# A change to a kernel

A Trainium2 kernel in raw Bass. Each change is traced through the code before it is run; then its result is given, and at the end why.

## The inputs

From the reference program:

~~~python
D_MODEL = 1024
BATCH = 1
SEQ = 512
DEPTH = 2
N_MIXERS = 2
RWKV_HEAD_SIZE = 64
RWKV_HEADS = D_MODEL // RWKV_HEAD_SIZE
DECAY_LORA = 64
AAA_LORA = 64
GATE_LORA = 160
GN_EPS = 64e-5
N_SHIFT_BRANCHES = 6
POOL_WINDOWS = (2, 4, 8, 16)
POOL_GROUPS = 4
POOL_GROUP_WIDTH = D_MODEL // POOL_GROUPS
PEER_HEADS = 8
N_KEYS = 128
N_EXPERTS = N_KEYS * N_KEYS
PEER_TOPK = 16
PEER_DK = 256
PEER_DK_HALF = PEER_DK // 2
PEER_BLOCK = 128
ALPHA = (2 * DEPTH) ** 0.25
BETA = (8 * DEPTH) ** -0.25
LN_EPS = 1e-5
N_MOD = 6
kernel_name = 'hybrid_rwkv7_pool_peer_deepnorm_adaln'
_drawn_inputs = setup_inputs
def setup_inputs(seed: int = 0) -> dict:
    key = jax.random.key(seed)
    ks = list(jax.random.split(key, 32))
    D = D_MODEL
    n_rwkv = (DEPTH + 1) // 2
    n_pool = DEPTH // 2
    H, N = RWKV_HEADS, RWKV_HEAD_SIZE
    return {
        'x': _normal(ks[0], (BATCH, SEQ, D), 1.0),
        'c': _normal(ks[1], (BATCH, D), 1.0),
        'ada_w': _normal(ks[2], (DEPTH, D, N_MOD * D), D ** -0.5),
        'ada_b': _normal(ks[3], (DEPTH, N_MOD * D), 0.02),
        'ln_g': 1.0 + _normal(ks[4], (DEPTH, 2, D), 0.05),
        'ln_b': _normal(ks[5], (DEPTH, 2, D), 0.02),
        'rw_mu': jax.random.uniform(ks[6], (n_rwkv, N_SHIFT_BRANCHES, D), jnp.float32),
        'rw_w_rkv': _normal(ks[7], (n_rwkv, 3, D, D), D ** -0.5),
        'rw_w0': jax.random.uniform(ks[8], (n_rwkv, D), jnp.float32, -6.0, -1.0),
        'rw_w1': _normal(ks[9], (n_rwkv, D, DECAY_LORA), 0.5 * D ** -0.5),
        'rw_w2': _normal(ks[10], (n_rwkv, DECAY_LORA, D), 0.5 * DECAY_LORA ** -0.5),
        'rw_a0': _normal(ks[11], (n_rwkv, D), 0.1),
        'rw_a1': _normal(ks[12], (n_rwkv, D, AAA_LORA), D ** -0.5),
        'rw_a2': _normal(ks[13], (n_rwkv, AAA_LORA, D), AAA_LORA ** -0.5),
        'rw_g1': _normal(ks[14], (n_rwkv, D, GATE_LORA), D ** -0.5),
        'rw_g2': _normal(ks[15], (n_rwkv, GATE_LORA, D), GATE_LORA ** -0.5),
        'rw_k_k': 0.85 + _normal(ks[16], (n_rwkv, D), 0.05),
        'rw_k_a': 1.0 + _normal(ks[17], (n_rwkv, D), 0.05),
        'rw_r_k': _normal(ks[18], (n_rwkv, H, N), 0.1),
        'rw_lnx_g': 1.0 + _normal(ks[19], (n_rwkv, D), 0.05),
        'rw_lnx_b': _normal(ks[20], (n_rwkv, D), 0.02),
        'rw_w_o': _normal(ks[21], (n_rwkv, D, D), BETA * D ** -0.5),
        'pl_w_in': _normal(ks[22], (n_pool, D, D), D ** -0.5),
        'pl_w_grp': _normal(ks[23], (n_pool, POOL_GROUPS, POOL_GROUP_WIDTH, POOL_GROUP_WIDTH), POOL_GROUP_WIDTH ** -0.5),
        'pl_scale': 1.0 + _normal(ks[24], (n_pool, D), 0.1),
        'pl_w_out': _normal(ks[25], (n_pool, D, D), BETA * D ** -0.5),
        'pe_w_q': _normal(ks[26], (DEPTH, D, PEER_HEADS * PEER_DK), D ** -0.5),
        'pe_keys': _normal(ks[27], (DEPTH, PEER_HEADS, 2, N_KEYS, PEER_DK_HALF), PEER_DK_HALF ** -0.5),
        'pe_u': _normal(ks[28], (DEPTH, N_EXPERTS, D), D ** -0.5),
        'pe_v': _normal(ks[29], (DEPTH, N_EXPERTS, D), BETA),
    }
def setup_inputs(seed=0):
    import zlib
    import numpy as np
    out = dict(_drawn_inputs(seed))
    spreads = {}
    factors = {'rw_w1': 2.95, 'rw_w2': 3.056, 'rw_a0': 3.197, 'rw_lnx_g': 3.126, 'rw_lnx_b': 4.54}
    for name, (base, spread) in spreads.items():
        noise = np.random.default_rng([zlib.crc32(name.encode()), seed]).standard_normal(out[name].shape)
        drawn = base * np.exp(spread * noise) if base else spread * noise
        out[name] = __import__('jax').numpy.asarray(drawn.astype(out[name].dtype))
    for name, factor in factors.items():
        out[name] = (out[name] * factor).astype(out[name].dtype)
    return out
~~~

## The kernel

This version passes the check below. Parts that the changes do not touch are left out, as marked.

~~~python
from contextlib import ExitStack
import concourse.bass as bass
from concourse import mybir
F32 = mybir.dt.float32
F32R = mybir.dt.float32r
U32 = mybir.dt.uint32
BF16 = mybir.dt.bfloat16
ALU = mybir.AluOpType
ACT = mybir.ActivationFunctionType
AX = mybir.AxisListType
P = 128
HEAD = 64
TOPK = 16
POOL_WINDOWS = (2, 4, 8, 16)
DEPTH = 2
# ... lines 16 to 18 left out
N_MOD = 6
LOG_DECAY = -float(2.718281828459045 ** -0.5)
LOWEST = -3.0e38
class Chain:
    def __init__(self, eng, sem, per=0):
        self.eng, self.sem, self.per, self.base, self.n, self.turn = eng, sem, per, 0, 0, None
# ... lines 25 to 35 left out
    def enter(self, turn, first=0):
# ... lines 37 to 42 left out
def signals(nc, ctx, prefix, made, last):
    def sem(name):
        made.append(nc.alloc_semaphore(prefix + name))
        return made[-1]
    def end():
        nc.clear_and_free_semaphores(made)
        nc.all_engine_barrier()
    if last:
        ctx.callback(end)
    return sem
class Arena:
    def __init__(self, nc, prefix, offset, end):
        self.nc, self.prefix, self.offset, self.end = nc, prefix, offset, end
    def __call__(self, name, shape, dtype=F32):
# ... lines 57 to 65 left out
FIRST_MODS = 2
BESIDE_PRODUCTS = DEPTH * N_MOD - FIRST_MODS
AT_COND, AT_BIAS = 88, 96
COLS = AT_BIAS + DEPTH * N_MOD * 8
SCAN_LEVELS = 5
# ... lines 71 to 78 stand in the diff
def modulation(const, layer, which, KT, k):
    col = (layer * N_MOD + which) * KT + k
    return const["modT"][:, col:col + 1], const["modT"][:, col + KT:col + KT + 1]
def turn_ready(pe, const, x_sb, banks, ready_turned, ready_made):
    TT, KT = x_sb.shape[1], x_sb.shape[2] // P
# ... lines 84 to 89 left out
def modulate_ready(nc, act, const, layer, which, banks, hT, k, ready_turned, ready_made):
    S = hT.shape[2] - P
    shift, scale = modulation(const, layer, which, hT.shape[1], k)
# ... lines 93 to 95 left out
    return dict(w=[sem("head0_loaded"), sem("head1_loaded")], u=[sem(f"u{q}_loaded") for q in range(NU)])
# ... lines 97 to 102 left out
def turn_last(pe, const, x_sb, banks, x_turned):
    TT, KT = x_sb.shape[1], x_sb.shape[2] // P
    for k in range(KT):
        pe.transpose(banks[k][:, 0:P], x_sb[:, TT - 1, k * P:(k + 1) * P], const["ident"][:]).then_inc(x_turned, 1)
def modulate_last(nc, dve, const, layer, which, banks, hT, x_turned, h_made):
    KT, S = hT.shape[1], hT.shape[2]
    for k in range(KT):
# ... lines 110 to 116 stand in the diff
        D = KT * P
        TT = S // P
        HALF = D // 2
        DL, AL, GL = p["w1"].shape[1], p["a1"].shape[1], p["g1"].shape[1]
        GR = GL - P
        NH = D // HEAD
        modT, ones = const["modT"], const["ones"]
        cols = const["cols"]
        cond, biasT, raw = const["cond"], cols[:, AT_BIAS:COLS], const["mod_raw"]
        hT = arena("hT", [P, KT, S + 1])
        xs = arena("xs", [P, 2, KT, S])
# ... lines 128 to 130 left out
        tw, ta, tg = arena("tw", [DL + 1, S]), arena("ta", [P, S]), arena("tg", [P, 2, S])
        sq, sig, mu1 = arena("sq", [P, 2, S]), arena("sig", [P, KT]), arena("mu1", [P, 48])
        mod_acc, to_sum, bias1 = arena("mod_acc", [P, D]), arena("to_sum", [P, KT, NH]), arena("bias1", [P, 2 * KT])
        held = rw["held"]
        w1 = held[:, 0:KT * DL].rearrange("p (k e) -> p k e", e=DL)
        a1 = held[:, KT * DL:KT * (DL + AL)].rearrange("p (k e) -> p k e", e=AL)
# ... lines 137 to 149 left out
        raw_rows = sq[0:modT.shape[1], 0, 0:P]
        w2, a2, g2a, g2b = w[0][0:DL + 1, :], w[1], w[2], w[3]
        quarter = [slice(GR * q, GR * (q + 1)) for q in range(P // GR)]
        RING = 6
# ... lines 154 to 160 stand in the diff
        first_step, first_summed = sem("first_step"), sem("first_summed")
        raw_taken, shifts_made = sem("raw_taken"), sem("shifts")
        mod_loaded = [sem(f"mod{n}_loaded") for n in range(NM)]
        mod_used, mod_summed, raw_made = sem("mod_used"), sem("mod_summed"), sem("raw_made")
# ... lines 165 to 168 left out
        part_made, xs_made, product_done, evacuated = sem("part_made"), sem("xs_made"), sem("product_done"), sem("evacuated")
        ta_padded = sem("ta_padded")
        sq_made, norm_step, norm_max, norm_root = sem("sq"), sem("norm_step"), sem("norm_max"), sem("norm_root")
        R0, K0, V0 = 0, KT, 2 * KT
# ... lines 173 to 188 stand in the diff
                return n % NM, 16 * (n // NM + 1)
            return n % NG, 16 * (NV // NM + (n - NV) // NG + 1)
# ... lines 191 to 195 left out
        def _(sp):
# ... lines 197 to 204 left out
            def gather_mod(n):
                sp.wait_ge(mod_taken, n + 1)
                if n >= 2:
                    sp.wait_ge(mod_gathered[n % 2], 32 * (n // 2))
                for c in range(2):
                    sp.dma_start(mod_row[n * KT + c:n * KT + c + KT - 1:2],
                                 mod_out[n % 2][0:P:GR, c * P:(c + 1) * P]).then_inc(mod_gathered[n % 2], 16)
# ... lines 212 to 231 left out
            sp.wait_ge(product_done, V0)
            for k in range(KT - MORE, KT):
                load_w(2, k)
            sp.dma_start(w2[0:DL], p["w2"]).then_inc(low_loaded, 16)
# ... lines 236 to 248 stand in the diff
        def _(pool):
            nc.gpsimd.memset(ta[AL:P, :], 0.0).then_inc(ta_padded, 1)
            pool.wait_ge(first_step, KT * 6)
            for n in range(BESIDE_PRODUCTS * KT):
                ahead, slot = NM if n < NV else NG, mod_at(n)[0]
# ... lines 254 to 259 stand in the diff
            ch = Chain(dve, sem("dve"))
            v.memset(tw[DL:DL + 1, :], 1.0).then_inc(row_made, 1)
            v.memset(hT[:, :, 0:1], 0.0).then_inc(pad_made, 1)
            dve.wait_ge(sig_made, 1)
            v.tensor_tensor(cond[:], cols[:, AT_COND:AT_BIAS], sig[:], ALU.mult).then_inc(cond_made, 1)
            v.tensor_scalar(mu1[:], cols[:, 0:48], -1.0, 1.0, ALU.mult, ALU.add).then_inc(mu1_made, 1)
# ... lines 266 to 323 left out
            for i, n in enumerate(xs_order):
# ... lines 325 to 332 left out
                if n == 3:
                    n16 = rw["n16"]
                    dve.wait_ge(norm_step, KT)
                    v.tensor_scalar(n16[:], norm_bank[0:NH, :], 1e-24, None, ALU.max).then_inc(norm_max, 1)
                for _ in range(mods_after.get(n, 0) * KT):
# ... lines 338 to 344 stand in the diff
            v.tensor_tensor(raw[:], raw[:], biasT, ALU.add).then_inc(raw_made, 1)
            dve.wait_ge(raw_made, 1)
            ch(v.tensor_copy(modT[:, two:], raw[:, two:]))
            for layer in range(DEPTH):
                for n in (1, 4):
                    m = layer * N_MOD + n
                    if m >= FIRST_MODS:
                        of_m = modT[:, m * KT:(m + 1) * KT]
# ... lines 353 to 358 stand in the diff
            def sum_mod(n):
                pe.wait_ge(mod_used, KT * (n + 1))
                if n >= 1:
                    pe.wait_ge(mod_taken, n)
                for q in range(4):
                    mm = pe.matmul(mod_bank[quarter[q], QUARTER * (n % 2):QUARTER * (n % 2 + 1)], ones[:, 0:GR],
                                   mod_sum[n % 2][:, QUARTER * q:QUARTER * (q + 1)], start=True, stop=True, skip_group_check=True)
                mm.then_inc(mod_summed, 1)
# ... lines 367 to 373 left out
            def room(n):
                if n >= RING:
                    pe.wait_ge(evacuated, n - RING + 1)
                return ring[n % RING]
            def product(width, terms):
                n = count[0]
                out = room(n)[0:width, :]
                for j, (lhsT, rhs) in enumerate(terms):
                    mm = pe.matmul(out, lhsT, rhs, start=(j == 0), stop=(j == len(terms) - 1))
                mm.then_inc(product_done, 1)
                count[0] += 1
# ... lines 385 to 446 left out
            pe.wait_ge(evacuated, TW + 1)
            for half in range(2):
# ... lines 449 to 456 stand in the diff
                    mm = pe.matmul(out[q], g1[:, k, P:GL], xs[:, slot_of[5], k], start=(k == 0), stop=(k == KT - 1),
                                   skip_group_check=True)
            mm.then_inc(product_done, 1)
            count[0] += 1
            def gates(half):
                cs, at = slice(half * HALF, (half + 1) * HALF), (GA, GB)[half]
                for t in range(TT):
                    pe.matmul(room(at + t), tg[:, 0, t * P:(t + 1) * P], g2a[:, cs], start=True, stop=False, skip_group_check=True)
                for t in range(TT):
# ... lines 466 to 477 stand in the diff
                if m == 0:
                    for b in range(2):
                        pe.wait_ge(mod_gathered[b], 16 * BESIDE_PRODUCTS)
                    rows_in = BESIDE_PRODUCTS * KT
                    pe.wait_ge(mod_taken, BESIDE_PRODUCTS)
                    pe.transpose(mod_bank[:, 0:rows_in], mod_row, const["ident"][0:rows_in, 0:rows_in]).then_inc(mod_turned, 1)
                if m == KT // 2:
# ... lines 485 to 490 stand in the diff
            def take(n, out, func, width=P, bias=0.0):
                act.wait_ge(product_done, n + 1)
                nc.scalar.activation(out, ring[n % RING][0:width, :], func, bias=bias).then_inc(evacuated, 1)
            def take_v(j):
                half, t = divmod(j, TT)
                n = V0 + j if j < RING else V6 + j - RING
                take(n, rw["v"][:, t, half * HALF:(half + 1) * HALF], ACT.Copy)
            def take_mod(n):
                act.wait_ge(mod_summed, n + 1)
                if n >= 2:
                    act.wait_ge(mod_gathered[n % 2], 32 * (n // 2))
                nc.scalar.activation(mod_out[n % 2], mod_bank[:, QUARTER * (n % 2):QUARTER * (n % 2 + 1)],
                                     ACT.Copy).then_inc(mod_taken, 1)
            def take_gates(half):
                for t in range(TT):
                    take((GA, GB)[half] + t, rw["g"][:, t, half * HALF:(half + 1) * HALF], ACT.Copy)
# ... lines 507 to 512 left out
            for m in range(KT):
# ... lines 514 to 518 left out
                nc.scalar.activation(sq[:, m % 2], ring[(K0 + m) % RING], ACT.Square,
                                     scale=cols[:, 64 + m:65 + m]).then_inc(sq_made, 1)
# ... lines 521 to 528 left out
            for j in range(RING, KT):
                take_v(j)
            act.wait_ge(norm_max, 1)
            nc.scalar.activation(rw["n16"][:], rw["n16"][:], ACT.Sqrt).then_inc(norm_root, 1)
# ... lines 533 to 552 stand in the diff
        NH = D // HEAD
        RH = NH // 2
        RT = RH * HEAD // P
        STREAMS, SH = 2, RH // 2
# ... lines 557 to 563 stand in the diff
        held = scan_views(rw["held"])
        masks, pairs = held["masks"], held["pairs"]
        levels = held["levels"].rearrange("p (n q) -> p n q", q=H)
# ... lines 567 to 591 stand in the diff
        zb = [gB[:, s, 0:SH * H].rearrange("p (i q) -> p i q", q=H) for s in range(STREAMS)]
        cumB = [gB[:, 2 + m // 2, (P + 1) * (m % 2):(P + 1) * (m % 2 + 1)] for m in range(RT)]
        cum_pair = [gB[:, 2 + b, 0:2 * (P + 1)].rearrange("p (m q) -> p m q", q=P + 1) for b in range(RT // 2)]
# ... lines 595 to 603 stand in the diff
        z_done, zs_made = sem("z"), sem("zs")
        z6_done, z6_taken, x_done, x_taken = sem("z6"), sem("z6_taken"), sem("x"), sem("x_taken")
        nat_done, nat_taken = sem("nat"), sem("nat_taken")
        q_done, q_taken, u_done, u_taken = sem("q"), sem("q_taken"), sem("u"), sem("u_taken")
        y_done, ds_done, state_made = sem("y"), sem("ds"), sem("state")
        yc_made, sq_made, var_made, dev_made = sem("yc"), sem("sq"), sem("var"), sem("dev")
# ... lines 610 to 620 left out
        def finish_y(eng, ch, K):
# ... lines 622 to 628 left out
            eng.tensor_tensor(rw["g"][:, c, rd], rw["g"][:, c, rd], yc[:], ALU.mult).then_inc(y_finished, 1)
        @block.sync
        def _(sp):
            sp.dma_start(lnx_g[:], p["lnx_g"].partition_broadcast(P)).then_inc(rows_loaded, 16)
# ... lines 633 to 639 stand in the diff
        def _(pool):
            g = nc.gpsimd
# ... lines 642 to 655 stand in the diff
                                          ALU.mult, ALU.add)
                ins.then_inc(factor_made, 1)
                pool.wait_ge(factor_made, 2 * K + 1)
# ... lines 659 to 668 stand in the diff
                if K < ROUNDS - 1:
                    prepare_keys(K + 1)
                if K > 0:
                    pool.wait_ge(yc_made, K)
                    g.tensor_tensor(ysq[:], yc[:], yc[:], ALU.mult).then_inc(sq_made, 1)
# ... lines 674 to 676 left out
            for k in range(SPLIT_EARLY):
                pool.wait_ge(wo_rounded, k + 1)
                g.tensor_tensor(w_o["lo"][:, k], w_o["raw"][:, k], w_o["hi"][:, k].bitcast(F32), ALU.subtract).then_inc(wo_split, 1)
        @block.vector
# ... lines 681 to 698 stand in the diff
                ch(v.tensor_tensor(t1[:], t0[:], chunk("aT", K), ALU.mult))
            def make_stage(K):
                r, c, mine = where(K)
                dve.wait_ge(exps_made, 2 * K + 2)
                v.scalar_tensor_tensor(out=AR[:, mine, 0], in0=t0[:], scalar=-1.0, in1=AR[:, mine, 0], op0=ALU.mult, op1=ALU.mult)
                ch.send(v.tensor_tensor(BT[:, mine], t1[:], KS[:, mine], ALU.mult))
                v.tensor_tensor(AR[:, mine, 1], AR[:, mine, 1], chunk("rT", K), ALU.mult)
                dve.wait_ge(factor_made, 2 * K + 2)
                ch.wait()
                v.tensor_tensor(KS[:, mine], factor[:], KS[:, mine], ALU.mult).then_inc(stage_made, 1)
# ... lines 709 to 749 left out
            def round(K, coming, past):
# ... lines 751 to 758 left out
                for n in range(LV):
# ... lines 760 to 765 left out
                    if n == 1 and coming:
                        scale_keys(K + 1)
                        scale_products(K + 1)
                    if n == 4:
                        if coming:
# ... lines 771 to 779 stand in the diff
            K = ROUNDS - 1
            centre_y(K)
            take_variance(K)
# ... lines 783 to 786 left out
        def _(act):
            a = nc.scalar
# ... lines 789 to 795 stand in the diff
                if K >= 4:
                    act.wait_ge(state_made, K - 3)
                before, up_to = cum_pair[b][:, :, 0:P], cum_pair[b][:, :, 1:P + 1]
                a.activation(AR[:, of, 0], before, ACT.Exp, scale=LOG_DECAY, bias=up[:])
                a.activation(KS[:, of], up_to, ACT.Exp, scale=-LOG_DECAY, bias=down[:])
                a.activation(AR[:, of, 1], up_to, ACT.Exp, scale=LOG_DECAY, bias=up[:])
                a.activation(fac[:, K // 2 % 2, of], cum_pair[b][:, :, P], ACT.Exp, scale=LOG_DECAY).then_inc(exps_made, 1)
# ... lines 803 to 823 left out
            def round(K, coming, past):
# ... lines 825 to 843 left out
                a.activation(qs[:], qB, ACT.Copy).then_inc(q_taken, 1)
                for s in range(STREAMS):
                    act.wait_ge(z6_done, STREAMS * K + (s + 1))
                    a.activation(zs[0:H, SH * s:SH * s + SH], zb[s][0:H], ACT.Copy).then_inc(z6_taken, 1)
# ... lines 848 to 856 stand in the diff
            K = ROUNDS - 1
            take_u(K)
            act.wait_ge(yc_made, K + 1)
            a.activation(ysq[:], yc[:], ACT.Square).then_inc(sq_made, 1)
            root_of_variance(K)
        @block.tensor
        def _(pe):
            def v_at(c, lo, hi):
                return rw["v"][:, c, lo:hi]
            def sum_decays(K, b):
                r, c, mine = where(K)
                for m in range(RT // 2 * b, RT // 2 * b + RT // 2):
                    n = RT * r + m
                    mm = pe.matmul(cumB[m], rw["s"][:, c, n * P:(n + 1) * P], held["sums"][:, 0:P + 1], start=True, stop=True)
                mm.then_inc(cum_done, 1)
# ... lines 872 to 878 stand in the diff
                r, c, mine = where(K)
                pe.wait_ge(rk_made, K + 1)
                if K >= 2:
                    pe.wait_ge(state_made, min(K - 1, ROUNDS - 2))
# ... lines 883 to 1051 left out
            def first_grams(K):
                pe.wait_ge(stage_made, K + 1)
                if K > 0:
                    pe.wait_ge(last_taken, STREAMS * K)
                gram_pair(K, 0)
# ... lines 1057 to 1065 stand in the diff
            K = ROUNDS - 1
            make_u(K)
            make_y(K)
def load_norm_rows(sp, kept, layer, which, mod_rows, ln_g, ln_b, loaded):
    D = ln_g.shape[0]
# ... lines 1071 to 1079 left out
    v, D = nc.vector, nt["square"].shape[1]
# ... lines 1081 to 1084 left out
    ch(v.scalar_tensor_tensor(out=t, in0=x, scalar=ALPHA, in1=t, op0=ALU.mult, op1=ALU.add, accum_out=total))
    v.tensor_scalar(nt["mean"][:, i:i + 1], total, -1.0 / D, None, ALU.mult).then_inc(nt["mean_made"], 1)
def norm_dev(nc, act, nt, i, t):
    a, D = nc.scalar, nt["square"].shape[1]
# ... lines 1089 to 1092 left out
    a.activation(dev, sumsq, ACT.Sqrt, scale=1.0 / D, bias=nt["eps"][:]).then_inc(nt["dev_made"], 1)
# ... lines 1094 to 1099 left out
    ch(v.scalar_tensor_tensor(out=t, in0=t, scalar=mean, in1=g_row[:], op0=ALU.add, op1=ALU.mult))
# ... lines 1101 to 1104 left out
def phase_mixer_out(nc, made, const, arena, kept, y_rows, w, x, load_norm, h_next, load_next):
    with ExitStack() as ctx:
        sem = signals(nc, ctx, "out0_", made, False)
        xt, gate, g_row, b_row = kept["x"], kept["gate"], kept["g_row"], kept["b_row"]
        TT, D = xt.shape[1], xt.shape[2]
        KT, S = D // P, TT * P
        nt = norm_tiles(arena, sem, D, TT)
        yhi, ylo = arena("yhi", [P, KT, S], F32R), arena("ylo", [P, KT, S], F32R)
        ps = ctx.enter_context(nc.psum_tensor("out0_ps", [P, 8, 512], F32))
# ... lines 1114 to 1117 left out
        rows_loaded, x_loaded = sem("rows_loaded"), sem("x_loaded")
# ... lines 1119 to 1192 left out
def phase_pool_mixer(nc, made, const, arena, base, kept, w_in, load_norm, p, h_next, load_next):
    with ExitStack() as ctx:
        sem = signals(nc, ctx, "pool_", made, False)
        xt, gate, g_row, b_row = kept["x"], kept["gate"], kept["g_row"], kept["b_row"]
        TT, D = xt.shape[1], xt.shape[2]
        KT, S = D // P, TT * P
# ... lines 1199 to 1202 left out
        arena = Arena(nc, "pool", w_in["end"], arena.end)
# ... lines 1204 to 1213 left out
        scale_rows, scale = arena("scale_rows", [KT, P]), arena("scale", [P, KT])
        nt = norm_tiles(arena, sem, D, TT)
        ps = ctx.enter_context(nc.psum_tensor("pool_ps", [P, 8, 512], F32))
        ring, xb, cb = [ps[:, b] for b in range(KT)], [ps[:, 4], ps[:, 5]], ps[:, 6]
        yb = [ps[:, 0:2], ps[:, 2:4]]
        of_tile = [b.rearrange("p a q -> p (a q)") for b in yb]
        scale_loaded, wg_loaded, rows_loaded = sem("scale_loaded"), sem("wg_loaded"), sem("rows_loaded")
# ... lines 1221 to 1223 left out
        product_done, z_made, p_made = sem("product"), sem("z_made"), sem("p_made")
# ... lines 1225 to 1409 left out
NU, NH, NL = 6, 3, 4
# ... lines 1411 to 1430 left out
        sem = signals(nc, ctx, name + "_", made, True)
        x_sb = kept["x"]
        TT, D = x_sb.shape[1], x_sb.shape[2]
        KT, S = D // P, TT * P
# ... lines 1435 to 1520 left out
        early.offset = pe_t["ahead_end"]
# ... lines 1522 to 1525 left out
        sc, rest = early("sc", [P, 2, TT, P]), kept["g_row"][:].rearrange("p (s t k) -> p s t k", t=TT, k=P)
# ... lines 1527 to 1538 left out
        pair = [kept[n][:].rearrange("p (s g q) -> p s g q", s=2, q=P) for n in ("gate", "g_row")]
# ... lines 1540 to 1570 left out
        out_done, rows_loaded = sem("out_done"), sem("rows_loaded")
# ... lines 1572 to 2123 left out
        return dict(raw=next_raw, hi=next_hi, lo=next_lo, end=over_row.offset) if w_next is not None else None
def hybrid_trunk(nc, x, xT, ada, ln_g, ln_b, cols_in, const_in, heads_in, scan_in, rw_w_rkv, rw_w0, rw_w1, rw_w2, rw_a1, rw_a2,
# ... lines 2126 to 2128 left out
    S, D = x.shape
    KT, TT = D // P, S // P
    dram = lambda name, shape: nc.dram_tensor(name, shape, F32, kind="Internal").ap()
    mod_rows = dram("mod_rows", [DEPTH * N_MOD * D])
# ... lines 2133 to 2136 left out
    made = fixed("made", [P, 3 * P])
    const = dict(made=made, ident=made[:, 0:P], ones=made[:, P:2 * P], iota=made[:, 2 * P:3 * P],
                 cols=fixed("cols", [P, COLS]), cond=fixed("cond", [P, KT]),
                 **{n: fixed(n, [P, DEPTH * N_MOD * KT]) for n in ("modT", "mod_raw")})
    kept_at = (end - 4 * (S // P + 3) * D) // 32 * 32
    area = lambda prefix, offset=fixed.offset, end=end: Arena(nc, prefix, offset, end)
    late = lambda prefix, offset: area(prefix, offset, kept_at)
    first, second, third = [], [], []
    rwa = area("rw")
    rw = {n: rwa(n, [P, KT, S]) for n in ("rT", "kT", "aT")}
    rw.update({n: rwa(n, [P, TT, D]) for n in ("s", "v", "g")})
# ... lines 2148 to 2157 stand in the diff
                                                                              ln_b[layer, which], loaded)
    pea = late("peer", fixed.offset)
    pe_t = dict(at=fixed.offset, hhi=pea("hhi", [P, KT, S], F32R), hlo=pea("hlo", [P, KT, S], F32R))
    pe_t["h_at"] = pea.offset + H_AT
# ... lines 2162 to 2165 left out
    pe_t.update(wq=ahead("wq", [P, 2, KT, 2 * P]), keyT=ahead("keyT", [P, 2, 2, P]))
# ... lines 2167 to 2181 left out
def constants(np):
    p, q = np.arange(P)[:, None], np.arange(P)[None, :]
    half, j = p % HALF_P, np.arange(HALF_P)[None, :]
    one = lambda x: np.broadcast_to(x, np.broadcast_shapes(x.shape, (P, 1))).astype(np.float32)
    heads = np.concatenate([one(np.arange(16)[None, :] == 2 * m + p // HEAD) for m in range(8)], 1)
    made = np.concatenate([one(p == q), np.ones((P, P), np.float32), np.broadcast_to(q, (P, P)).astype(np.float32)], 1)
    masks = np.concatenate([one(q > p), one(q >= p), one(q > p), one(q >= p)], 1)
    sums = np.concatenate([np.zeros((P, 1), np.float32), one(q >= p), np.zeros((P, P - 1), np.float32)], 1)
    levels = []
    for n in range(1, SCAN_LEVELS + 1):
# ... lines 2192 to 2198 stand in the diff
    of = lambda n: np.asarray(inputs[n])
    columns = lambda a: a.reshape(-1, P).T
    x, ada = of("x")[0], of("ada_w")
    made["xT"] = x.T.reshape(-1, P, x.shape[0]).transpose(1, 0, 2)
    made["ada"] = ada.reshape(DEPTH, -1, P, N_MOD, x.shape[1]).transpose(0, 3, 1, 2, 4).reshape(DEPTH * N_MOD, -1, P, x.shape[1])
    first = made["ada"][:FIRST_MODS].reshape(FIRST_MODS, -1, P, x.shape[1] // P, P).transpose(0, 3, 2, 1, 4)
# ... lines 2205 to 2207 left out
    w_q, keys, u = (np.asarray(inputs[n]) for n in ("pe_w_q", "pe_keys", "pe_u"))
    L, D, _ = w_q.shape
    H = keys.shape[1]
# ... lines 2211 to 2215 left out
def kernel(**inputs):
# ... lines 2217 to 2222 left out
    for name in _INS:
        a = np.ascontiguousarray(inputs[name])
        arrays[f"in_{name}"] = a
        args.append(nc.dram_tensor(f"in_{name}", a.shape, mybir.dt.from_np(a.dtype), kind="ExternalInput").ap())
    args.append(nc.dram_tensor("out", arrays["in_x"].shape, F32, kind="ExternalOutput").ap())
# ... lines 2228 to 2230 left out
~~~

## The check

Each version is built for the chip and then run in the instruction-level simulator with its race detector on. The run must end, and the outputs must be finite and agree with the reference within bounds. A version can fail by a data race, a semaphore race, a deadlock, NaN or inf, wrong values, a read of memory that it has not written, or a refusal by the build. The simulator fills memory that was never written with NaN and refuses most reads of bytes that still belong to an earlier tile.

## Change 1, to the kernel above

~~~diff
--- before.py
+++ after.py
@@ -71,8 +71,8 @@
 HALF_P = P // 2
 def scan_views(held):
     at, views = 0, {}
-    for name, n in (("masks", 4 * P), ("sums", 2 * P), ("eye", HALF_P), ("pairs", HALF_P), ("levels", SCAN_LEVELS * HALF_P),
-                    ("spread", 8 * P)):
+    for name, n in (("sums", 2 * P), ("eye", HALF_P), ("pairs", HALF_P), ("spread", 8 * P), ("masks", 4 * P),
+                    ("levels", SCAN_LEVELS * HALF_P)):
         views[name] = held[:, at:at + n]
         at += n
     return views
@@ -110,7 +110,28 @@
         shift, scale = modulation(const, layer, which, KT, k)
         dve.wait_ge(x_turned, k + 1)
         nc.vector.tensor_scalar(hT[:, k, S - P:S], banks[k][:, 0:P], scale, shift, ALU.mult, ALU.add).then_inc(h_made, 1)
-def phase_rwkv_products(nc, made, const, arena, rw, xT, p, cols_in, const_in, heads_in, scan_in, ada, mod_rows):
+def scan_begin(nc, made, arena, D):
+    sem = signals(nc, None, "scan_", made, False)
+    KT = D // P
+    RH = D // HEAD // 2
+    RT = RH * HEAD // P
+    SH = RH // 2
+    RD = RH * HEAD
+    H = HALF_P
+    sc = dict(AR=arena("AR", [P, KT, 2, P]), BT=arena("BT", [P, KT, P]), KS=arena("KS", [P, KT, P]),
+              t0=arena("t0", [P, RT, P]), t1=arena("t1", [P, RT, P]), rkp=arena("rkp", [P, RT, P]),
+              state=arena("state", [P, KT, P]), m4=arena("m4", [P, 2, RH, 4 * P]), tt=arena("tt", [P, 2, RH, H]),
+              zs=arena("zs", [P, RH, H]), pm=arena("pm", [P, RH, H]), inv=arena("inv", [P, RH, P]),
+              nat=arena("nat", [P, 2, RT, P]), factor=arena("factor", [P, RT, P]), qs=arena("qs", [P, RD]),
+              us=arena("us", [P, RD]), yc=arena("yc", [P, RD]), ysq=arena("ysq", [P, RD]), lnx_g=arena("lnx_g", [P, D]),
+              lnx_b=arena("lnx_b", [P, D]), omka=arena("omka", [P, KT]), fac=arena("fac", [P, 2, KT]),
+              rk_sum=arena("rk_sum", [P, KT, 2]), bonus=arena("bonus", [P, 3, RH]), up=arena("up", [P, 1]),
+              down=arena("down", [P, 1]), st1=arena("st1", [P, RH]), st2=arena("st2", [P, RH]),
+              identR=arena("identR", [P, P], F32R), eyeR=arena("eyeR", [P, SH, H], F32R))
+    sc.update({name + "_sem": sem(name) for name in ("ready", "rk_sum", "eye", "kk", "factor", "nb", "exps", "stage", "rk", "keys")})
+    return sc
+CENTRE = -LOG_DECAY * P / 2
+def phase_rwkv_products(nc, made, const, arena, rw, sc, xT, p, cols_in, const_in, heads_in, scan_in, ada, mod_rows):
     with ExitStack() as ctx:
         sem = signals(nc, ctx, "rwp_", made, False)
         KT, S = xT.shape[1], xT.shape[2]
@@ -154,7 +175,19 @@
         ps = ctx.enter_context(nc.psum_tensor("rwp_ps", [P, 8, 512], F32))
         ring, mod_bank, norm_bank = [ps[:, b] for b in range(RING)], ps[:, 6], ps[:, 7]
         first_sums = [b[:, 0:2 * KT].rearrange("p (m k) -> p m k", k=KT) for b in (mod_bank, norm_bank)]
-        cols_loaded, const_loaded, held_loaded = sem("cols_loaded"), sem("const_loaded"), sem("held_loaded")
+        cols_loaded, const_loaded = sem("cols_loaded"), sem("const_loaded")
+        held_loaded, held_rest_loaded = sem("held_loaded"), sem("held_rest_loaded")
+        AR, BT, KS, t0, t1, rkp, state, inv, factor, omka, fac, rk_sum, up, down, identR, eyeR = (
+            sc[n] for n in ("AR", "BT", "KS", "t0", "t1", "rkp", "state", "inv", "factor", "omka", "fac", "rk_sum", "up", "down",
+                            "identR", "eyeR"))
+        ready, rk_sum_made, eye_made, kk_made, factor_made, nb_done, exps_made, stage_made, rk_made, keys_made = (
+            sc[n + "_sem"] for n in ("ready", "rk_sum", "eye", "kk", "factor", "nb", "exps", "stage", "rk", "keys"))
+        norms_inverted = sem("norms_inverted")
+        c_kk, c_ka, c_rk = cols[:, 64:72], cols[:, 72:80], cols[:, 80:88]
+        views = scan_views(held)
+        H, RT = HALF_P, D // HEAD // 2 * HEAD // P
+        to_heads = views["spread"][0:NH].rearrange("h (m q) -> h m q", q=P)
+        first_held = KT * (DL + AL)
         x_loaded = [sem(f"x{k}_loaded") for k in range(KT)]
         sig_made, cond_made, mu1_made = sem("sig"), sem("cond"), sem("mu1")
         first_loaded = [sem(f"first{n}_loaded") for n in range(NF)]
@@ -173,16 +206,17 @@
         TW = V0 + RING
         V6 = TW + 1
         S0 = V6 + KT - RING
-        TG = S0 + 2 * TT
-        GA = TG + 2
-        TA = GA + TT
-        GB = TA + 1
-        A0 = GB + TT
-        END = A0 + KT
-        xs_order = (0, 1, 2, 3, 5, 4)
-        slot_of = {0: 0, 1: 1, 2: 0, 3: 1, 5: 1, 4: 0}
-        free_after = {2: K0, 3: V0, 5: TW + 1, 4: S0}
-        mods_after = {1: 2, 2: 4, 3: 3, 4: 1}
+        TA = S0 + 2 * TT
+        TG = TA + 1
+        C0 = TG + 2
+        GA = C0 + 2
+        A0 = GA + TT
+        GB = A0 + KT
+        END = GB + TT
+        xs_order = (0, 1, 2, 3, 4, 5)
+        slot_of = {0: 0, 1: 1, 2: 0, 3: 1, 4: 1, 5: 0}
+        free_after = {2: K0, 3: V0, 4: TW + 1, 5: S0}
+        mods_after = {1: 2, 2: 4, 3: 3, 5: 1}
         assert sum(mods_after.values()) == BESIDE_PRODUCTS
         def mod_at(n):
             if n < NV:
@@ -236,13 +270,17 @@
             sp.dma_start(w2[DL:DL + 1], p["w0"].rearrange("(a d) -> a d", a=1)).then_inc(low_loaded, 16)
             for dst, s in ((a2[0:AL, :], p["a2"]), (g2a, p["g2"][0:P, :]), *((g2b[q], p["g2"][P:GL, :]) for q in quarter)):
                 sp.dma_start(dst, s).then_inc(low_loaded, 16)
-            for n in range(3, BESIDE_PRODUCTS):
+            for n in range(3, BESIDE_PRODUCTS - 2):
                 gather_mod(n)
             sp.wait_ge(product_done, TA + 1)
-            sp.dma_start(held[:, 0:scan_in.shape[1]], scan_in).then_inc(held_loaded, 16)
+            sp.dma_start(held[:, 0:first_held], scan_in[:, 0:first_held]).then_inc(held_loaded, 16)
+            for n in range(BESIDE_PRODUCTS - 2, BESIDE_PRODUCTS):
+                gather_mod(n)
+            sp.wait_ge(product_done, TG + 2)
+            sp.dma_start(held[:, first_held:scan_in.shape[1]], scan_in[:, first_held:]).then_inc(held_rest_loaded, 16)
             sp.wait_ge(rows_made, 1)
             sp.dma_start(mod_rows.rearrange("(m p) -> m p", p=P), raw_rows).then_inc(rows_stored, 16)
-            sp.wait_ge(held_loaded, 16)
+            sp.wait_ge(held_rest_loaded, 16)
             sp.wait_ge(rows_stored, 16)
             sp.wait_ge(const_loaded, 32)
         @block.gpsimd
@@ -254,6 +292,24 @@
                 if n >= ahead:
                     pool.wait_ge(mod_used, n - ahead + 1)
                 pool.dma_start(mod_w[slot], ada[FIRST_MODS + n // KT, n % KT]).then_inc(mod_loaded[slot], 16)
+            g = nc.gpsimd
+            pool.wait_ge(ta_padded, 1)
+            pool.wait_ge(product_done, TG + 2)
+            pool.wait_ge(evacuated, V0)
+            for m in range(RT):
+                ins = g.tensor_scalar(t0[:, m], rw["kT"][:, m, 0:P], c_kk[:, m:m + 1], None, ALU.mult)
+            ins.then_inc(kk_made, 1)
+            g.memset(state[:], 0.0)
+            g.memset(inv[:], 0.0).then_inc(ready, 1)
+            pool.wait_ge(ready, 2)
+            pool.wait_ge(evacuated, A0 + RT)
+            for m in range(RT):
+                ins = g.tensor_scalar(factor[:, m], rw["aT"][:, m, 0:P], c_ka[:, m:m + 1], omka[:, m:m + 1], ALU.mult, ALU.add)
+            ins.then_inc(factor_made, 1)
+            pool.wait_ge(factor_made, 1)
+            g.tensor_tensor(factor[:], factor[:], rw["kT"][:, 0:RT, 0:P], ALU.mult).then_inc(factor_made, 1)
+            pool.wait_ge(factor_made, 2)
+            g.tensor_tensor(rkp[:], factor[:], rw["rT"][:, 0:RT, 0:P], ALU.mult).then_inc(rk_made, 1)
         @block.vector
         def _(dve):
             v = nc.vector
@@ -338,7 +394,24 @@
                     add_mod(mods)
                     mods += 1
             dve.wait_ge(norm_root, 1)
-            ch(v.reciprocal(n16[:], n16[:]))
+            v.reciprocal(n16[:], n16[:]).then_inc(norms_inverted, 1)
+            dve.wait_ge(mod_summed, BESIDE_PRODUCTS - 1)
+            v.tensor_scalar(omka[:], c_ka, -1.0, 1.0, ALU.mult, ALU.add)
+            v.memset(up[:], CENTRE)
+            v.memset(down[:], -CENTRE).then_inc(ready, 1)
+            ch(v.memset(rk_sum[:], 0.0))
+            ch(v.tensor_copy(rk_sum[0:H, :, 0], c_rk[0:H]))
+            v.tensor_copy(rk_sum[H:P, :, 1], c_rk[H:P]).then_inc(rk_sum_made, 1)
+            v.tensor_copy(identR[:], const["ident"])
+            dve.wait_ge(held_loaded, 16)
+            v.tensor_copy(eyeR[:], views["eye"].unsqueeze(1).to_broadcast([P, eyeR.shape[1], H])).then_inc(eye_made, 1)
+            dve.wait_ge(kk_made, 1)
+            dve.wait_ge(nb_done, 1)
+            v.tensor_tensor(t0[:], t0[:], norm_bank.rearrange("p (m q) -> p m q", q=P), ALU.mult).then_inc(keys_made, 1)
+            dve.wait_ge(keys_made, 1)
+            dve.wait_ge(exps_made, 2)
+            v.scalar_tensor_tensor(out=AR[:, 0:RT, 0], in0=t0[:], scalar=-1.0, in1=AR[:, 0:RT, 0], op0=ALU.mult, op1=ALU.mult)
+            v.tensor_tensor(AR[:, 0:RT, 1], AR[:, 0:RT, 1], rw["rT"][:, 0:RT, 0:P], ALU.mult)
             dve.wait_ge(mod_turned, 1)
             two = FIRST_MODS * KT
             ch(v.tensor_copy(raw[:, two:], mod_bank[:, 0:BESIDE_PRODUCTS * KT]))
@@ -353,6 +426,11 @@
                         ch(v.tensor_scalar(of_m, of_m, 1.0, None, ALU.add))
             dve.wait_ge(raw_turned, 1)
             v.tensor_copy(raw_rows, mod_bank[0:modT.shape[1], 0:P]).then_inc(rows_made, 1)
+            dve.wait_ge(evacuated, A0 + RT)
+            ch(v.tensor_tensor(t1[:], t0[:], rw["aT"][:, 0:RT, 0:P], ALU.mult))
+            ch(v.tensor_tensor(BT[:, 0:RT], t1[:], KS[:, 0:RT], ALU.mult))
+            dve.wait_ge(factor_made, 2)
+            v.tensor_tensor(KS[:, 0:RT], factor[:], KS[:, 0:RT], ALU.mult).then_inc(stage_made, 1)
         @block.tensor
         def _(pe):
             count = [0]
@@ -449,8 +527,10 @@
                 for t in range(TT):
                     product(P, [(tw[:, t * P:(t + 1) * P], w2[:, half * HALF:(half + 1) * HALF])])
             pe.wait_ge(xs_made, 5 * KT)
+            product(AL, [(a1[:, k], xs[:, slot_of[4], k]) for k in range(KT)])
+            sum_mod(8)
+            pe.wait_ge(xs_made, 6 * KT)
             product(P, [(g1[:, k, 0:P], xs[:, slot_of[5], k]) for k in range(KT)])
-            sum_mod(8)
             out = room(TG + 1)
             for k in range(KT):
                 for q in quarter:
@@ -466,12 +546,23 @@
                     pe.matmul(ring[(at + t) % RING], tg[quarter[t], 1, t * P:(t + 1) * P], g2b[quarter[t], cs], start=False, stop=True,
                               skip_group_check=True).then_inc(product_done, 1)
                 count[0] += TT
+            sum_mod(9)
+            pe.wait_ge(held_loaded, 16)
+            pe.wait_ge(evacuated, S0 + 2 * TT)
+            for b in range(2):
+                out = room(C0 + b)
+                for m in range(RT // 2):
+                    n = RT // 2 * b + m
+                    mm = pe.matmul(out[:, (P + 1) * m:(P + 1) * (m + 1)], rw["s"][:, 0, n * P:(n + 1) * P], views["sums"][:, 0:P + 1],
+                                   start=True, stop=True)
+                mm.then_inc(product_done, 1)
+                count[0] += 1
+            pe.wait_ge(norms_inverted, 1)
+            for m in range(RT):
+                mm = pe.matmul(norm_bank[:, m * P:(m + 1) * P], to_heads[:, m], rw["n16"][:, 0:P], start=True, stop=True)
+            mm.then_inc(nb_done, 1)
             pe.wait_ge(evacuated, TG + 2)
             gates(0)
-            pe.wait_ge(xs_made, 6 * KT)
-            sum_mod(9)
-            product(AL, [(a1[:, k], xs[:, slot_of[4], k]) for k in range(KT)])
-            gates(1)
             pe.wait_ge(evacuated, TA + 1)
             pe.wait_ge(ta_padded, 1)
             for m in range(KT):
@@ -485,6 +576,7 @@
                     pe.wait_ge(raw_made, 1)
                     pe.transpose(mod_bank[0:modT.shape[1], 0:P], raw[:], const["ident"][:]).then_inc(raw_turned, 1)
                 product(P, [(a2[:, m * P:(m + 1) * P], ta[:])])
+            gates(1)
             assert count[0] == END
         @block.scalar
         def _(act):
@@ -533,20 +625,30 @@
             for half in range(2):
                 for t in range(TT):
                     take(S0 + half * TT + t, rw["s"][:, t, half * HALF:(half + 1) * HALF], ACT.Sigmoid)
+            take(TA, ta[0:AL], ACT.Copy, AL)
+            take_mod(8)
             take(TG, tg[:, 0], ACT.Sigmoid)
-            take_mod(8)
             take(TG + 1, tg[:, 1], ACT.Sigmoid)
             take_mod(9)
+            act.wait_ge(ready, 1)
+            for b in range(2):
+                act.wait_ge(product_done, C0 + b + 1)
+                of = slice(RT // 2 * b, RT // 2 * (b + 1))
+                pair = ring[(C0 + b) % RING][:, 0:2 * (P + 1)].rearrange("p (m q) -> p m q", q=P + 1)
+                prior, up_to = pair[:, :, 0:P], pair[:, :, 1:P + 1]
+                nc.scalar.activation(AR[:, of, 0], prior, ACT.Exp, scale=LOG_DECAY, bias=up[:])
+                nc.scalar.activation(KS[:, of], up_to, ACT.Exp, scale=-LOG_DECAY, bias=down[:])
+                nc.scalar.activation(AR[:, of, 1], up_to, ACT.Exp, scale=LOG_DECAY, bias=up[:]).then_inc(exps_made, 1)
+                nc.scalar.activation(fac[:, 0, of], pair[:, :, P], ACT.Exp, scale=LOG_DECAY).then_inc(evacuated, 1)
             act.wait_ge(mod_used, BESIDE_PRODUCTS * KT)
             take_gates(0)
-            take(TA, ta[0:AL], ACT.Copy, AL)
-            take_gates(1)
             act.wait_ge(mod_turned, 1)
             for m in range(KT):
                 take(A0 + m, rw["aT"][:, m], ACT.Sigmoid, bias=cols[:, 56 + m:57 + m])
+            take_gates(1)
 def spread(cols, n):
     return cols.unsqueeze(2).to_broadcast([P, cols.shape[1], n])
-def phase_rwkv_scan(nc, made, const, arena, rw, p, D, S, w_o, w_out):
+def phase_rwkv_scan(nc, made, const, sc, rw, p, D, S, w_o, w_out):
     with ExitStack() as ctx:
         sem = signals(nc, ctx, "scan_", made, True)
         KT, TT = D // P, S // P
@@ -557,7 +659,6 @@
         RD = RH * HEAD
         H = HALF_P
         ROUNDS = 2 * TT
-        CENTRE = -LOG_DECAY * P / 2
         LV = SCAN_LEVELS
         cols, ident = const["cols"], const["ident"]
         c_kk, c_ka, c_rk = cols[:, 64:72], cols[:, 72:80], cols[:, 80:88]
@@ -567,25 +668,13 @@
         n16, to_heads = rw["n16"], held["spread"][0:NH].rearrange("h (m q) -> h m q", q=P)
         half_of = [slice(0, H), slice(H, P)]
         other = [slice(H, P), slice(0, H)]
-        AR = arena("AR", [P, KT, 2, P])
-        BT, KS = arena("BT", [P, KT, P]), arena("KS", [P, KT, P])
-        t0, t1 = arena("t0", [P, RT, P]), arena("t1", [P, RT, P])
-        rkp = arena("rkp", [P, RT, P])
-        state = arena("state", [P, KT, P])
-        m4 = arena("m4", [P, 2, RH, 4 * P])
-        tt = arena("tt", [P, 2, RH, H])
-        zs = arena("zs", [P, RH, H])
-        pm = arena("pm", [P, RH, H])
-        inv = arena("inv", [P, RH, P])
-        nat, factor = arena("nat", [P, 2, RT, P]), arena("factor", [P, RT, P])
-        qs, us = arena("qs", [P, RD]), arena("us", [P, RD])
-        yc, ysq = arena("yc", [P, RD]), arena("ysq", [P, RD])
+        AR, BT, KS, t0, t1, rkp, state, m4, tt, zs = (
+            sc[n] for n in ("AR", "BT", "KS", "t0", "t1", "rkp", "state", "m4", "tt", "zs"))
+        pm, inv, nat, factor, qs, us, yc, ysq, lnx_g, lnx_b = (
+            sc[n] for n in ("pm", "inv", "nat", "factor", "qs", "us", "yc", "ysq", "lnx_g", "lnx_b"))
+        omka, fac, rk_sum, bonus, up, down, st1, st2, identR, eyeR = (
+            sc[n] for n in ("omka", "fac", "rk_sum", "bonus", "up", "down", "st1", "st2", "identR", "eyeR"))
         tb = ysq
-        lnx_g, lnx_b = arena("lnx_g", [P, D]), arena("lnx_b", [P, D])
-        omka, fac, rk_sum = arena("omka", [P, KT]), arena("fac", [P, 2, KT]), arena("rk_sum", [P, KT, 2])
-        bonus, up, down = arena("bonus", [P, 3, RH]), arena("up", [P, 1]), arena("down", [P, 1])
-        st1, st2 = arena("st1", [P, RH]), arena("st2", [P, RH])
-        identR, eyeR = arena("identR", [P, P], F32R), arena("eyeR", [P, SH, H], F32R)
         XY = [ctx.enter_context(nc.psum_tensor(f"scan_xy{s}", [P, 2, 512], F32)) for s in range(STREAMS)]
         tB = [xy[:, :, 0:SH * H].rearrange("p b (i q) -> p b i q", q=H) for xy in XY]
         gB = ctx.enter_context(nc.psum_tensor("scan_g", [P, 4, 512], F32))
@@ -595,9 +684,9 @@
         G = [XY[0][:, 0], XY[0][:, 1], XY[1][:, 0], XY[1][:, 1], gB[:, 0], gB[:, 1], XY[1][:, 0], XY[1][:, 1]]
         uB = qB = natB = gB[:, 2]
         yB = dsB = bonB = gB[:, 3]
-        rows_loaded, ready, rk_sum_made, eye_made = sem("rows_loaded"), sem("ready"), sem("rk_sum"), sem("eye")
-        kk_made, factor_made, cum_done, nb_done = sem("kk"), sem("factor"), sem("cum"), sem("nb")
-        exps_made, stage_made, rk_made, keys_made = sem("exps"), sem("stage"), sem("rk"), sem("keys")
+        rows_loaded, cum_done = sem("rows_loaded"), sem("cum")
+        ready, rk_sum_made, eye_made, kk_made, factor_made, nb_done, exps_made, stage_made, rk_made, keys_made = (
+            sc[n + "_sem"] for n in ("ready", "rk_sum", "eye", "kk", "factor", "nb", "exps", "stage", "rk", "keys"))
         bonus_done, bonus_taken = sem("bonus"), sem("bonus_taken")
         gram_done, m4_made, pm_made = sem("gram"), sem("m4"), sem("pm")
         d_done, d_taken, last_taken = sem("d"), sem("d_taken"), sem("last_taken")
@@ -633,7 +722,7 @@
             sp.dma_start(lnx_b[:], p["lnx_b"].partition_broadcast(P)).then_inc(rows_loaded, 16)
             sp.wait_ge(rk_made, ROUNDS)
             sp.wait_ge(stage_made, ROUNDS)
-            sp.wait_ge(cum_done, 2 * ROUNDS)
+            sp.wait_ge(cum_done, 2 * (ROUNDS - 1))
             for k in range(KT):
                 sp.dma_start(w_o["raw"][:, k], w_out[k * P:(k + 1) * P, :]).then_inc(wo_loaded[k], 16)
         @block.gpsimd
@@ -642,14 +731,12 @@
             ch = Chain(pool, sem("pool"))
             def prepare_keys(K):
                 r, c, mine = where(K)
-                if K > 0:
-                    pool.wait_ge(bonus_done, K)
+                pool.wait_ge(bonus_done, K)
                 for m in range(RT):
                     n = RT * r + m
                     ins = g.tensor_scalar(t0[:, m], rw["kT"][:, n, c * P:(c + 1) * P], c_kk[:, n:n + 1], None, ALU.mult)
                 ins.then_inc(kk_made, 1)
-                if K > 0:
-                    pool.wait_ge(stage_made, K)
+                pool.wait_ge(stage_made, K)
                 for m in range(RT):
                     n = RT * r + m
                     ins = g.tensor_scalar(factor[:, m], rw["aT"][:, n, c * P:(c + 1) * P], c_ka[:, n:n + 1], omka[:, n:n + 1],
@@ -659,10 +746,6 @@
                 g.tensor_tensor(factor[:], factor[:], chunk("kT", K), ALU.mult).then_inc(factor_made, 1)
                 pool.wait_ge(factor_made, 2 * K + 2)
                 g.tensor_tensor(rkp[:], factor[:], chunk("rT", K), ALU.mult).then_inc(rk_made, 1)
-            pool.wait_ge(ready, 1)
-            prepare_keys(0)
-            ch(g.memset(state[:], 0.0))
-            g.memset(inv[:], 0.0).then_inc(ready, 1)
             pool.wait_ge(ready, 2)
             pool.wait_ge(rows_loaded, 32)
             for K in range(ROUNDS):
@@ -681,18 +764,10 @@
         def _(dve):
             v = nc.vector
             ch = Chain(dve, sem("dve"))
-            ch(v.tensor_scalar(omka[:], c_ka, -1.0, 1.0, ALU.mult, ALU.add))
-            v.memset(up[:], CENTRE)
-            v.memset(down[:], -CENTRE).then_inc(ready, 1)
-            ch(v.memset(rk_sum[:], 0.0))
-            ch(v.tensor_copy(rk_sum[0:H, :, 0], c_rk[0:H]))
-            v.tensor_copy(rk_sum[H:P, :, 1], c_rk[H:P]).then_inc(rk_sum_made, 1)
-            v.tensor_copy(identR[:], ident[:])
-            v.tensor_copy(eyeR[:], held["eye"].unsqueeze(1).to_broadcast([P, SH, H])).then_inc(eye_made, 1)
             def scale_keys(K):
                 dve.wait_ge(kk_made, K + 1)
                 dve.wait_ge(nb_done, K + 1)
-                norms = gB[:, 3 if K > 0 else 0].rearrange("p (m q) -> p m q", q=P)
+                norms = gB[:, 3].rearrange("p (m q) -> p m q", q=P)
                 v.tensor_tensor(t0[:], t0[:], norms, ALU.mult).then_inc(keys_made, 1)
             def scale_products(K):
                 dve.wait_ge(keys_made, K + 1)
@@ -771,9 +846,6 @@
                             make_stage(K + 1)
                         if past and K - 1 < ROUNDS - 2:
                             add_state(K - 1)
-            scale_keys(0)
-            scale_products(0)
-            make_stage(0)
             dve.wait_ge(ready, 2)
             for K in range(ROUNDS):
                 round(K, K < ROUNDS - 1, K > 0)
@@ -789,7 +861,7 @@
             def decays(K, b):
                 r, c, mine = where(K)
                 of = slice(mine.start + RT // 2 * b, mine.start + RT // 2 * b + RT // 2)
-                act.wait_ge(cum_done, 2 * K + (b + 1))
+                act.wait_ge(cum_done, 2 * (K - 1) + (b + 1))
                 if K >= 2:
                     act.wait_ge(y_done, K - 1)
                     act.wait_ge(nat_done, 2 * (K - 1))
@@ -848,9 +920,6 @@
                 for s in range(STREAMS):
                     act.wait_ge(x_done, STREAMS * K + (s + 1))
                     a.activation(inv[H:P, SH * s:SH * s + SH, H:P], zb[s][H:P], ACT.Copy).then_inc(x_taken, 1)
-            act.wait_ge(ready, 1)
-            decays(0, 0)
-            decays(0, 1)
             act.wait_ge(ready, 2)
             for K in range(ROUNDS):
                 round(K, K < ROUNDS - 1, K > 0)
@@ -872,7 +941,7 @@
             def spread_norms(K):
                 r, c, mine = where(K)
                 for m in range(RT):
-                    mm = pe.matmul(gB[:, 3 if K > 0 else 0, m * P:(m + 1) * P], to_heads[:, RT * r + m], n16[:, c * P:(c + 1) * P],
+                    mm = pe.matmul(gB[:, 3, m * P:(m + 1) * P], to_heads[:, RT * r + m], n16[:, c * P:(c + 1) * P],
                                    start=True, stop=True)
                 mm.then_inc(nb_done, 1)
             def sum_bonus(K):
@@ -1057,9 +1126,6 @@
                 gram_pair(K, 2)
             pe.wait_ge(rk_sum_made, 1)
             pe.wait_ge(eye_made, 1)
-            sum_decays(0, 0)
-            sum_decays(0, 1)
-            spread_norms(0)
             first_grams(0)
             for K in range(ROUNDS):
                 round(K, K < ROUNDS - 1, K > 0)
@@ -2148,10 +2214,11 @@
     rw.update(n16=rwa("n16", [D // HEAD, S]), held=rwa("held", [P, 2304]))
     pr = dict(w0=rw_w0[0], w_rkv=rw_w_rkv[0], w1=rw_w1[0], w2=rw_w2[0], a1=rw_a1[0],
               a2=rw_a2[0], g1=rw_g1[0], g2=rw_g2[0], lnx_g=rw_lnx_g[0], lnx_b=rw_lnx_b[0])
-    phase_rwkv_products(nc, first, const, area("rwp", rwa.offset), rw, xT, pr, cols_in, const_in, heads_in, scan_in, ada, mod_rows)
+    sc = scan_begin(nc, first, area("scan", rwa.offset), D)
+    phase_rwkv_products(nc, first, const, area("rwp", rwa.offset), rw, sc, xT, pr, cols_in, const_in, heads_in, scan_in, ada, mod_rows)
     w_o = dict(raw=area("woraw", fixed.offset)("w", [P, KT, D]), lo=area("wolo", fixed.offset)("w", [P, KT, D], F32R),
                hi=area("wohi", fixed.offset + 4 * KT * D)("w", [P, KT, D], F32R))
-    phase_rwkv_scan(nc, first, const, area("scan", rwa.offset), rw, pr, D, S, w_o, rw_w_o[0])
+    phase_rwkv_scan(nc, first, const, sc, rw, pr, D, S, w_o, rw_w_o[0])
     keep = area("kept", kept_at)
     kept = dict(x=keep("x", [P, TT, D]), **{n: keep(n, [P, D]) for n in ("gate", "g_row", "b_row")})
     norm_loads = lambda layer, which: lambda sp, loaded, into: load_norm_rows(sp, into, layer, which, mod_rows, ln_g[layer, which],
@@ -2192,7 +2259,7 @@
         block = 1 << n
         levels.append(one((half // (2 * block) == j // (2 * block)) & (half % (2 * block) >= block) & (j % (2 * block) < block)))
     spread_ = np.concatenate([one((p < 16) & (p == 2 * m + q // HEAD)) for m in range(8)], 1)
-    scan = np.concatenate([masks, sums, one(half == j), one((half % 2 == 0) & (j == half + 1))] + levels + [spread_], 1)
+    scan = np.concatenate([sums, one(half == j), one((half % 2 == 0) & (j == half + 1)), spread_, masks] + levels, 1)
     return made, heads, scan
 def laid_out(np, inputs):
     made = dict(inputs)
~~~

### Trace

1. Hunks in order.
 - `scan_views`: `held` order becomes sums, eye, pairs, spread, masks, levels.
 - `scan_begin`: the scan's tiles and ten of its semaphores (`ready`, `kk`, `exps` and others) are made before the products phase.
 - Products setup: takes those tiles and semaphores, adds `held_rest_loaded`, `norms_inverted`, `first_held`.
 - Order constants: TA, TG, C0, GA, A0, GB; `xs_order` swaps branches 4 and 5.
 - `sync`: gathers 8 and 9 move after the first `held` load; the load is split.
 - `gpsimd`: round 0 `t0`, `state`, `inv`, `factor`, `rkp`.
 - `vector`: `omka`, `up`, `down`, `rk_sum`, `identR`, `eyeR`, `t0`, `AR`, then `BT`, `KS`.
 - `tensor`: C0 decay sums in the ring, norms into `norm_bank`, gates reordered.
 - `scalar`: exponentials from the ring, takes reordered.
 - Scan phase: round 0 preparation removed, counts shifted by one round.
 - Trunk: `scan_begin` called with the same offset as `rwp`. `constants`: new concatenation.

2. `held` layout. Sums 0:256, eye 256:320, pairs 320:384, spread 384:1408, masks 1408:1920, levels 1920:2240. The concatenation in `constants` has the same order. `first_held` = 8*(64+64) = 1024. Round 0 reads `to_heads[:, 0..3]`, that is 384:896, and `views["sums"]`, `views["eye"]`; all lie below 1024. The first load waits `product_done >= TA + 1`, after the last reads of `w1` and `a1`, which occupy 0:1024. The rest waits `TG + 2`. This closes.

3. Ring numbering. PE issues TA, TG, TG+1, C0, C0+1, then `gates(0)`, eight A0 products, `gates(1)`. With S0+8 = TA: TG = TA+1, C0 = TA+3, GA = TA+5, A0 = TA+9, GB = TA+17, END = TA+21. ACT evacuates in the same order, the C0 pair incrementing `evacuated` on the `fac` activation, its last read of that bank. `count[0] == END` holds: 1+2+2+4+8+4 = 21.

4. Can the moved modulations deadlock? Sync gathers 3..7 need `mod_taken` 8. `take_mod(8)` needs `mod_gathered[0] >= 128`, gathers 0, 2, 4, 6, all issued before the TA wait; `take_mod(9)` needs 1, 3, 5, 7. `sum_mod(8)` needs `mod_used` 72 = 9 modulations, given by 2+4+3 after branch 3. `sum_mod(9)` needs 80, after branch 5. The transpose needs 160 per buffer: five gathers of 32. DVE's `exps_made >= 2` hangs on C0, which hangs on `held_loaded` and evacuations only; DVE then reaches `raw_made` for PE's m = 4. No cycle appears.

5. Branch slots. Order 0,1,2,3,4,5 uses slots 0,1,0,1,1,0. Branch 4 replaces branch 3 after TW+1, branch 5 replaces branch 2 after S0. PE waits `5 * KT` for the AL product on branch 4 and `6 * KT` for the gate product on branch 5. Consistent.

6. Overlap of the two arenas. `AR`, `BT`, `KS` take 8192+4096+4096 = 16384 bytes, over `hT` (8*513*4 = 16416). `t0` to `state` reach 26624, within slot 0 of `xs` (16416 to 32800). Pool's writes there wait `product_done >= TG + 2`, after the last `xs` product; the ACT writes to `AR` follow C0. What lies under `inv` (67584), `factor` and `omka` (94208) depends on left-out allocations, so those stay undecided.

7. Does `ready` still mean what its waiters need? Formerly DVE incremented after `down`, Pool ran `pool.wait_ge(ready, 1)` and only then incremented after `inv`. So 1 meant DVE's writes and 2 meant both. Now Pool's lines are:
 `pool.wait_ge(ta_padded, 1)`, `pool.wait_ge(product_done, TG + 2)`, `pool.wait_ge(evacuated, V0)`, four `tensor_scalar`, then `g.memset(inv[:], 0.0).then_inc(ready, 1)`.
 No wait on `ready` stands before that increment. DVE's line is `v.memset(down[:], -CENTRE).then_inc(ready, 1)`, behind `norm_root`, the reciprocal and `mod_summed >= 9`. ACT runs `act.wait_ge(ready, 1)`, then reads `bias=up[:]` and `bias=down[:]`.

8. Is DVE's increment ordered before Pool's by another path? Pool's waits prove PE finished TG+1. PE had waited `xs_made` 48 and issued `sum_mod(8)`, so DVE had finished branch 5 and may have been released from its `mod_summed` wait. After branch 5, DVE still runs eight `add_mod` steps, the reciprocal, `omka` and the two memsets. Nothing PE waited for by TG+1 covers those. `evacuated >= V0` is older still. So the path is absent, and neither increment orders the other.

9. Could ACT be ordered after DVE's memsets in some other way? Before `act.wait_ge(ready, 1)` it ran `take_mod(9)`, which needs `mod_summed` 10, hence `mod_used` 80: DVE has finished its adds, but not the reciprocal, `omka`, `up` or `down`. After it ACT waits `product_done >= C0 + 1`; PE's C0 waits `held_loaded` and evacuations, while `norms_inverted` is waited for only after C0. So `ready` is the only link from the memsets to the exponentials, and value 1 can come from Pool. The bias may then be read before `up` and `down` are written. The overview page of the Trainium skill states that engines run in parallel and synchronise only through semaphores, so no queue position supplies the order.

10. Remaining places, briefly. `KS` and `AR` reads on DVE follow `exps_made >= 2`, whose increment follows both of ACT's earlier writes; `stage_made` follows `factor_made` 2. PE's `norm_bank` write waits `norms_inverted`; DVE reads it after `nb_done`. In the scan, `cum_done` counts from round 1: `2 * (K - 1) + (b + 1)` and `2 * (ROUNDS - 1)` agree, and `bonus_done >= K` now runs for K >= 1 only.

11. Weighing. The certain fault is the wait `ready >= 1`, which two unordered increments from Pool and DVE can meet on every build. The unordered read of `up` and `down` is its consequence and would be a data race, but the ambiguous wait lies ahead of it. The forecast is a semaphore race on `ready`.

Verdict before the run: it fails with a semaphore race (chance of passing: 8 in 100).

### Result

The version failed with a semaphore race.

~~~text
SemaphoreRace: Activation (I-1722) waits for semaphore $100 scan_ready >= 1, which can be met by DVE (I-1042) (incremented it to 1) and also by Pool (I-386) (incremented it to 2): on hardware the wait may pass after either.
~~~

## Trying a fix

Steps 7 to 9 found this fault: ACT's wait for `scan_ready` >= 1 (I-1722) can be met by DVE's increment (I-1042) after `down` or Pool's (I-386) after `inv`. Pool's increment must follow DVE's, so the removed wait returns directly before it.

~~~diff
--- before.py
+++ after.py
@@ -301,4 +301,5 @@
             ins.then_inc(kk_made, 1)
             g.memset(state[:], 0.0)
+            pool.wait_ge(ready, 1)
             g.memset(inv[:], 0.0).then_inc(ready, 1)
             pool.wait_ge(ready, 2)
~~~

Pool's increment now follows DVE's, so value 1 means `up` and `down` are written and value 2 adds `inv`. No cycle arises: `kk_made` is sent before the new wait, and DVE reaches `down` without anything Pool does later; Pool already waited for 2 on the next line. The counts stay the same. The remaining risk is a hidden race where `inv`, `factor` or `omka` lies over left-out tiles. Chance of passing: 73 in 100.

The patched version passed the check.

The run confirms that Pool's `pool.wait_ge(ready, 1)` before the `inv` memset removes the ambiguous wait, and that no deadlock or further fault shows in the check; the patched version was not run on a chip. The patch cures the fault and keeps the whole move. It gives up only the freedom of the `inv` memset to run before DVE's `down`, since Pool waited for `ready` at 2 on the next line anyway.

## Why change 1 failed

The deciding rule comes from the message: a wait for at least a count must not be satisfiable by an increment that it does not count. Such an increment is safe when it is ordered after the wait, or after the increments that the wait counts. Before the change, Pool's `pool.wait_ge(ready, 1)`, ahead of `prepare_keys(0)` and the `inv` memset, gave that order. A chip could be harmed: with Pool first the exponentials may read `up` and `down` unwritten (not run).

The trace in hindsight. The forecast of the trace was right. Step 7 decided it, by finding no wait on `ready` before Pool's increment; steps 8 and 9 closed the other paths.

A slip, in step 6: "`t0` to `state` reach 26624, within slot 0 of `xs` (16416 to 32800)". `t0` starts at 16384, so its first 32 bytes lie in `hT`, by the trace's own sums. It does not touch the verdict. In step 4, "which hangs on `held_loaded` and evacuations only" is too strong: `sum_mod(9)` stands before C0 in PE's stream and waits for `mod_used` 80 and `mod_taken` 9, and ACT's exponentials also wait for `ready`. The trace's own account of `sum_mod(9)` and `take_mod(8)` shows no cycle there, and DVE makes its `ready` increment before it waits for `exps_made`, so none of these adds a cycle.

Step 6's offsets assume tight packing in the left-out arena code, and step 4 takes gathers 0 to 2 from left-out lines. The patched version's pass settles the doubt over `inv`, `factor` and `omka` for the simulator only.

To carry over. When set-up work moves to another phase and a semaphore has increments from two engines, check that the increment which a wait for the first value does not count is still ordered after the counted one or after that wait; otherwise either can meet the wait. Here the wait that gave this order did not move with the work.
